# A change to a kernel

A Trainium2 kernel in raw Bass. Each change is traced through the code before it is run; then its result is given, and at the end why.

## The inputs

From the reference program:

~~~python
D_MODEL = 1024
BATCH = 1
SEQ = 256
DEPTH = 2
N_MIXERS = 2
N_A_LAYERS = (DEPTH + 1) // 2
N_B_LAYERS = DEPTH // 2
RMS_EPS = 1e-6
NEG_INF = -1e30
A_GROUPS = ((128, 1), (512, 4), (2048, 16))
A_N_GROUPS = len(A_GROUPS)
A_HEADS = 16
A_HEAD_DIM = D_MODEL // A_HEADS
A_WIDTH = A_HEADS * A_HEAD_DIM
A_IN_WIDTH = A_N_GROUPS * 3 * A_WIDTH
ROPE_THETA = 10000.0
B_HEADS = 4
B_KEY_DIM = D_MODEL // 2 // B_HEADS
B_VAL_DIM = D_MODEL // B_HEADS
B_QK_WIDTH = B_HEADS * B_KEY_DIM
B_V_WIDTH = B_HEADS * B_VAL_DIM
B_GATE_RANK = 16
B_GATE_TAU = 16.0
B_CHUNK = 64
B_IN_WIDTH = 2 * B_QK_WIDTH + 2 * B_V_WIDTH + 2 * B_GATE_RANK
FFN_HIDDEN = -(-8 * D_MODEL // (3 * 256)) * 256
DEPTH_2 = 1
CTX_LEN = 256
GRID_W = 64
ATTN_HEADS = 8
ATTN_KV_HEADS = 2
ATTN_GROUP = ATTN_HEADS // ATTN_KV_HEADS
HEAD_DIM = 128
ROPE_AXIS_DIM = HEAD_DIM // 2
Q_BLOCK = 128
GDN_HEADS = 8
GDN_DK = 128
GDN_DV = 128
GDN_CHUNK = 64
SHORT_CONV = 3
D_FF = 2816
FFN_CONV = 3
NORM_EPS = 1e-6
def setup_inputs(seed=0):
    out = dict(first_inputs(seed))
    for name, value in second_inputs(seed + 1).items():
        if name != "x":
            out[name + "_2"] = value
    return out
def setup_inputs(seed=0):
    import zlib
    import numpy as np
    out = dict(_drawn_inputs(seed))
    spreads = {}
    factors = {'a_q_norm': 8.0,
     'a_k_norm': 8.0,
     'b_gate_bias_f': 3.76,
     'b_gate_bias_b': 3.673,
     'b_out_norm': 15.504,
     'ctx_2': 19.087,
     'c_ctx_2': 10.196,
     'b_mod_2': 4.142,
     'q_norm_w_2': 200.0,
     'k_norm_w_2': 200.0,
     'a_log_2': 3.342,
     'gdn_norm_w_2': 41.039,
     'ffn_conv_b_2': 34.761}
    for name, (base, spread) in spreads.items():
        noise = np.random.default_rng([zlib.crc32(name.encode()), seed]).standard_normal(out[name].shape)
        drawn = base * np.exp(spread * noise) if base else spread * noise
        out[name] = jnp.asarray(drawn.astype(out[name].dtype))
    for name, factor in factors.items():
        out[name] = (out[name] * factor).astype(out[name].dtype)
    return out
~~~

## The kernel

This version passes the check below. Parts that the changes do not touch are left out, as marked.

~~~python
from contextlib import contextmanager
import concourse.bass as bass
from concourse import mybir
import numpy as np
F32 = mybir.dt.float32
F32R = mybir.dt.float32r
I32 = mybir.dt.int32
ALU = mybir.AluOpType
ACT = mybir.ActivationFunctionType
AX = mybir.AxisListType
P = 128
D = 1024
KT = D // P
# ... lines 14 to 16 left out
CW = 512
# ... lines 18 to 24 left out
CHUNK = 64
NCH = SEQ // CHUNK
FF = 2816
FT = FF // P
N_FFC = FF // 256
# ... lines 30 to 60 left out
    both = []
# ... lines 62 to 84 left out
        self.sem, self.by, self.n, self.counts = nc.alloc_semaphore("s_" + name), by, 0, newest
    def inc(self, ins):
        ins.then_inc(self.sem, 1)
        self.n += 1
        if self.counts:
            Signal.newest[self.by] = (self.sem, self.n)
# ... lines 91 to 136 left out
        i_ = act.activation(self.whi[:, h % NHI, k, :], self.raw[:, h % NRAW, k, :], ACT.Copy)
# ... lines 138 to 165 left out
def build(nc, ins, out, const_at, vec_at, row_at):
# ... lines 167 to 180 left out
    ps = nc.alloc_psum_tensor("ps", [P, 8, 512], F32)
# ... lines 182 to 185 left out
    grow = place("grow", [P, 2, D])
    gcol = place("gcol", [P, 2, KT])
# ... lines 188 to 209 left out
    class Carve:
        def __init__(self, start=0, end=arena_n, of=None, lead=0):
            self.at, self.end, self.lead = start, end + lead, lead
            self.of, self.zero = (wide, XS) if of is None else (of, 0)
        def __call__(self, *shape):
            n = int(np.prod(shape))
            at = self.zero + self.at + (GAP - self.lead if self.zero and self.at >= 0 else 0)
            v = self.of[:, at:at + n]
            self.at += n
            assert self.at <= self.end, (self.at, self.end)
            names = "abcdef"[:len(shape)]
            if len(shape) > 1:
                v = v.rearrange(f"p ({' '.join(names)}) -> p {' '.join(names)}", **dict(zip(names, shape)))
            return v
# ... lines 224 to 232 left out
    ident = const("ident")
    W = Weights(nc, raw, whi, wlo)
    class Stage:
        def __init__(self):
            self.upto = [Signal.newest[e] for e in ("pe", "act", "dve", "pool") if e in Signal.newest]
        def meet(self, eng):
            for sem, n in self.upto:
# ... lines 240 to 270 left out
    def chunk_feat(chunk, banks, both=False, blocks=range(4), keep=False, stage=None, seq=0, between=None):
# ... lines 272 to 294 left out
    def chunk_pairs(chunk, bank, x, between=None):
# ... lines 296 to 309 left out
    class Split:
# ... lines 311 to 326 left out
        def on_pe(self, groups=range(KT // 2)):
            for g in groups:
                for j in range(2):
                    for t in range(TT):
                        i_ = pe.transpose(ps[:, self.banks[g], (j * 2 + t) * P:(j * 2 + t + 1) * P], self.src(t, 2 * g + j), ident)
                xs_tr.inc(i_)
# ... lines 333 to 342 left out
        def on_act(self, groups=range(KT // 2)):
            for g in groups:
                hs = self.half(0, g)
                if self.shift is not None:
                    act.wait_ge(xs_mod.sem, self.mod0 + g + 1)
                    i_ = act.activation(hs, self.staged(g), ACT.Copy)
                else:
                    act.wait_ge(xs_tr.sem, self.tr0 + g + 1)
                    if self.scale is None and self.perm is None:
                        i_ = act.activation(hs, self.view(g), ACT.Copy)
                    else:
                        for k in range(2):
                            by = 1.0 if self.scale is None else self.scale[:, 2 * g + k:2 * g + k + 1]
                            i_ = act.activation(self.put(hs[:, k]), self.seen(self.view(g)[:, k]), ACT.Copy, scale=by)
                xs_hi.inc(i_)
        def on_dve(self, groups=range(KT // 2)):
            if self.shift is not None:
                for g in groups:
                    dve.wait_ge(xs_tr.sem, self.tr0 + g + 1)
                    for k in range(2):
                        kk = 2 * g + k
                        i_ = dve.tensor_scalar(self.staged(g)[:, k], self.view(g)[:, k], self.scale[:, kk:kk + 1],
                                               self.shift[:, kk:kk + 1], ALU.mult, ALU.add)
                    xs_mod.inc(i_)
            for g in groups:
                hs, ls = self.half(0, g), self.half(1, g)
                dve.wait_ge(xs_hi.sem, self.hi0 + g + 1)
                if self.shift is not None:
                    i_ = dve.tensor_tensor(ls, self.staged(g), hs.bitcast(F32), ALU.subtract)
                elif self.scale is None and self.perm is None:
                    i_ = dve.tensor_tensor(ls, self.view(g), hs.bitcast(F32), ALU.subtract)
                else:
                    for k in range(2):
                        if self.scale is None:
                            i_ = dve.tensor_tensor(self.put(ls[:, k]), self.seen(self.view(g)[:, k]), self.put(hs[:, k].bitcast(F32)),
                                                   ALU.subtract)
                        else:
                            i_ = dve.scalar_tensor_tensor(self.put(ls[:, k]), self.seen(self.view(g)[:, k]), self.scale[:, 2 * g + k:2 * g + k + 1],
                                                          self.put(hs[:, k].bitcast(F32)), ALU.mult, ALU.subtract)
                xs_lo.inc(i_)
    nw_raw = Signal(nc, "dma", "narrow_in")
    x_in = [rows_in, nw_raw]
    def first_norm(scale, chunk):
# ... lines 386 to 392 left out
        def on_act():
            act.wait_ge(vs.sem, vs.n)
            act.activation(small[:, 5:6], eps_col, ACT.Sqrt)
            for t in range(TT):
                act.wait_ge(x_in[t].sem, 16)
                as_.inc(act.activation(sq, resid[:, t, :], ACT.Square, scale=D ** -0.5, accum_out=st[:, t:t + 1]))
                act.wait_ge(as_.sem, as_.n)
                st_rt.inc(act.activation(st[:, t:t + 1], st[:, t:t + 1], ACT.Sqrt, bias=eps_col))
            W.hi(chunk[0])
            act.wait_ge(first_in.sem, first_in.n)
            split.on_act()
            W.hi(chunk[1])
        def on_dve():
            for t in range(TT):
                dve.wait_ge(st_rt.sem, rt0 + t + 1)
                vs.inc(dve.reciprocal(st[:, t:t + 1], st[:, t:t + 1]))
                dve.wait_ge(vs.sem, vs.n)
                dve.wait_ge(x_in[t].sem, 16)
                st_ready.inc(dve.tensor_scalar(xn[:, t, :], resid[:, t, :], st[:, t:t + 1], None, ALU.mult))
            W.lo(chunk[0])
            dve.wait_ge(first_in.sem, first_in.n)
            split.on_dve()
            W.lo(chunk[1])
        def on_pe():
            pe.wait_ge(first_in.sem, first_in.n)
            for _ in range(8):
                pe.matmul(ps[:, 0, 0:P], ident, ident, start=True, stop=True)
            for t in range(TT):
                pe.wait_ge(st_ready.sem, sc0 + t + 1)
                split.tile_on_pe(t)
            for _ in range(16):
                pe.matmul(ps[:, 0, 0:P], ident, ident, start=True, stop=True)
# ... lines 425 to 427 left out
    def last_tok(chunk, banks, seq, behind=None):
        for t, b in enumerate(banks):
            for s, half in enumerate(chunk):
# ... lines 431 to 433 left out
                for k in range(HK):
                    kk, t0 = s * HK + k, t * P
                    i_ = mm3(ps[:, b, :], xh(kk, t0, t0 + P, seq), xl(kk, t0, t0 + P, seq), wh[:, k, :], wl[:, k, :], kk == 0, kk == KT - 1)
# ... lines 437 to 440 left out
            if behind is not None:
                behind[t]()
# ... lines 443 to 447 left out
    class Norm:
        def __init__(self, start, scale, shift=None, perm=None, bank=0, to=None):
            c = Carve(start=start)
            self.bank, self.to = bank, to
# ... lines 452 to 454 left out
        def on_act(self, t, at):
            act.wait_ge(added.sem, at)
            as_.inc(act.activation(self.sq, resid[:, t, :], ACT.Square, scale=D ** -0.5, accum_out=self.st[:, t:t + 1]))
            act.wait_ge(as_.sem, as_.n)
            st_rt.inc(act.activation(self.st[:, t:t + 1], self.st[:, t:t + 1], ACT.Sqrt, bias=eps_col))
            self.root[t] = st_rt.n
        def on_dve(self, t):
            dve.wait_ge(st_rt.sem, self.root[t])
            vs.inc(dve.reciprocal(self.st[:, t:t + 1], self.st[:, t:t + 1]))
            dve.wait_ge(vs.sem, vs.n)
            st_ready.inc(dve.tensor_scalar(self.xn[:, t, :], resid[:, t, :], self.st[:, t:t + 1], None, ALU.mult))
            self.ready[t] = st_ready.n
        def split(self, last, ahead=None):
            parts = Split(lambda t, k: self.xn[:, t, k * P:(k + 1) * P], 0, self.stage, self.scale, self.shift, self.perm, self.bank, to=self.to)
# ... lines 469 to 471 left out
            for t in range(TT):
                pe.wait_ge(st_ready.sem, self.ready[t])
                parts.tile_on_pe(t)
                if ahead is None:
                    keep_warm((self.bank + 4) % 8, (2, 2 if self.shift is None else 4)[t])
            W.hi(last)
            parts.on_act()
            if ahead is not None:
                ahead(1)
                W.lo(last)
                parts.on_dve()
            else:
                parts.on_dve()
                W.lo(last)
    class Deferred:
        def __init__(self, start, scale, to, r, rb, hi0):
            c = Carve(start=start)
# ... lines 489 to 494 left out
        def group_pe(self, g, tiles):
            for t in tiles:
                for j in range(2):
                    i_ = pe.transpose(ps[:, 4 + g % 2, (j * 2 + t) * P:(j * 2 + t + 1) * P], resid[:, t, (2 * g + j) * P:(2 * g + j + 1) * P], ident)
# ... lines 499 to 515 left out
        def rows_pe(self):
            pe.wait_ge(st_ready.sem, self.ready)
            for t in range(TT):
                i_ = pe.matmul(ps[:, 6, t * P:(t + 1) * P], self.r[:, t:t + 1].to_broadcast([P, P]), ident, start=True, stop=True)
            tile_ok.inc(i_)
            self.rows_at = tile_ok.n
        def on_act(self, nxt):
            assert xs_hi.n == self.hi0
            self.parts.on_act((0, 1))
            W.hi(nxt[1])
            self.parts.on_act((2, 3))
            W.hi(nxt[2])
            for t in range(TT):
                act.wait_ge(added.sem, self.at + t + 2)
                as_.inc(act.activation(self.sq, resid[:, t, :], ACT.Square, scale=D ** -0.5, accum_out=self.r[:, t:t + 1]))
                act.wait_ge(as_.sem, as_.n)
            st_rt.inc(act.activation(self.r, self.r, ACT.Sqrt, bias=eps_col))
            self.root = st_rt.n
        def on_dve(self, nxt):
            W.lo(nxt[1])
            self.parts.on_dve((2, 3))
            W.lo(nxt[2])
            dve.wait_ge(st_rt.sem, self.root)
            st_ready.inc(dve.reciprocal(self.r, self.r))
            self.ready = st_ready.n
# ... lines 541 to 544 left out
    def first_rows(chunk, bank, t, seq, rows):
# ... lines 546 to 549 left out
        for k in rows:
            i_ = mm3(ps[:, bank, :], xh(k, t * P, (t + 1) * P, seq), xl(k, t * P, (t + 1) * P, seq), wh[:, k, :], wl[:, k, :], k == 0, False)
        return i_
    def second_rows(chunk, bank, t, seq, rows):
# ... lines 554 to 556 left out
        for k in rows:
            mm3(ps[:, bank, :], xh(HK + k, t * P, (t + 1) * P, seq), xl(HK + k, t * P, (t + 1) * P, seq), wh[:, k, :], wl[:, k, :], False, False)
    def add_product(chunks, b0, b1, seq, nxt, norm, gate=None, tmp=None, rows=range(HK)):
        a0, deferred = added.n, isinstance(norm, Deferred)
        def on_pe():
            chunk_tok(chunks[0], (b0, b0 + 1), (2 * seq, 2 * seq + 1), (1,), rows=rows)
            last_tok(chunks[1], (b1, b1 + 1), seq, (norm.early_pe, norm.tile_0_pe) if deferred else None)
        def on_act():
            for h in (*chunks[1], nxt[0]):
                W.hi(h)
            if deferred:
                norm.on_act(nxt)
                return
            for t in range(TT):
                norm.on_act(t, a0 + t + 1)
# ... lines 572 to 604 left out
        return on_pe, on_act, on_dve
    nw_hi = Signal(nc, "act", "narrow_hi")
    nw_lo, nw_out = Signal(nc, "dve", "narrow_lo"), Signal(nc, "pe", "narrow_out")
    def narrow(srcs, raw_, halves, bank, n, m=32, seq=0):
# ... lines 609 to 613 left out
        def on_act():
            act.wait_ge(nw_raw.sem, n_in)
            nw_hi.inc(act.activation(halves[:, 0], raw_, ACT.Copy))
        def on_dve():
            dve.wait_ge(nw_raw.sem, n_in)
            dve.wait_ge(nw_hi.sem, lo_at)
            nw_lo.inc(dve.tensor_tensor(halves[:, 1], raw_, halves[:, 0].bitcast(F32), ALU.subtract))
        def on_pe():
            pe.wait_ge(nw_lo.sem, lo_at)
            wait_xs(0)
            wait_xs(1)
            for k in range(KT):
                if n == SEQ:
                    rh, rl = xs[:, 2 * seq, k, :], xs[:, 2 * seq + 1, k, :]
                else:
                    rh, rl = xs[:, 0:4:2, k, :], xs[:, 1:4:2, k, :]
                i_ = mm3(ps[0:m, bank, 0:n], halves[:, 0, k, :], halves[:, 1, k, :], rh, rl, k == 0, k == KT - 1)
            nw_out.inc(i_)
        return on_load, on_act, on_dve, on_pe, out_at
    ff_y0, ff_act, ff_hi = (Signal(nc, "act", "ffn_" + n) for n in ("mid", "act", "hi"))
    ff_y, ff_val, ff_lo = (Signal(nc, "dve", "ffn_" + n) for n in ("conv", "val", "lo"))
    DOWN = ((0, (HK, HK)), (8, (HK, HK)), (16, (HK, 2)))
    def ffn(up, down, nxt, norm, conv=None, gate=None, beside=None, at_=None, ahead=None, mod=None, x=xf, pre=None):
        c = Carve(end=HID)
        tmp, val = c(2, 2, SEQ), c(2, 2, SEQ)
        yb = c(2, 4, SEQ) if conv is not None else None
# ... lines 640 to 647 left out
        def tap(ci, q, t):
            return conv[:, q // 2, t, ci * 2 + q % 2:ci * 2 + q % 2 + 1]
        def on_pe():
            for ci in range(N_FFC):
                if ci >= 2:
                    pe.wait_ge(ff_val.sem, v0 + ci - 1)
                if mod is not None:
                    mod.on_pe(ci)
                chunk_pairs(up[ci], 2 * (ci % 2), x, {(0, 0): pre.tile_1_pe, (1, 1): pre.rows_pe} if pre is not None and ci == 0 else None)
            for n in range(2):
                if n and beside is not None:
                    beside.on_pe(1)
                for j, (k0, nks) in enumerate(DOWN):
                    if n and j == 2:
                        break
                    if n == 0:
                        pe.wait_ge(ff_lo.sem, l0 + min(k0 // 2 + HK, N_FFC))
                    if mod is not None and (n or j):
                        mod.on_pe(N_FFC + 3 * n + j)
                    for s, half in enumerate(down[n][j]):
# ... lines 668 to 671 left out
                        if (n, j, s) == (0, 0, 0) and (beside is not None or mod is not None):
                            pe.wait_ge(ff_val.sem, v0 + N_FFC)
                            if beside is not None:
                                beside.on_pe(0)
                            if mod is not None:
                                mod.on_pe(N_FFC)
            if mod is not None:
                mod.on_pe(N_FFC + 5, last=True)
# ... lines 680 to 697 left out
        def on_act():
            at_.meet(act)
            for ci in range(N_FFC):
                par, g0 = ci % 2, 2 * (ci % 2)
                blocks = ps[:, g0:g0 + 2, :].rearrange("p b (q n) -> p (b q) n", q=2)
                if conv is None or ci == 0:
# ... lines 704 to 712 left out
                elif conv is None:
                    ff_act.inc(act.activation(tmp[:, par, :, :], blocks[:, 0:2], ACT.Silu))
                else:
# ... lines 716 to 718 left out
                    if ci + 1 < N_FFC:
# ... lines 720 to 722 left out
                    if ci + 1 < N_FFC:
                        W.hi(order[ci + 1][1])
                act.wait_ge(ff_val.sem, v0 + ci + 1)
                ff_hi.inc(act.activation(hid[:, 0, ci * 2:ci * 2 + 2, :], val[:, par, :, :], ACT.Copy))
            for i, chunk in enumerate(order[N_FFC:]):
                if i in (1, 4) and beside is not None:
                    beside.on_act(i // 4)
# ... lines 730 to 736 left out
        def on_dve():
            at_.meet(dve)
            for ci in range(N_FFC):
                par, g0 = ci % 2, 2 * (ci % 2)
                blocks = ps[:, g0:g0 + 2, :].rearrange("p b (q n) -> p (b q) n", q=2)
                if conv is None or ci == 0:
# ... lines 743 to 752 left out
                if conv is not None:
# ... lines 754 to 763 left out
                    if ci + 1 < N_FFC:
# ... lines 765 to 771 left out
                if conv is not None and ci + 1 < N_FFC:
# ... lines 773 to 777 left out
                if mod is not None:
                    mod.on_dve(ci)
            rest = order[N_FFC:]
            for n in range(2):
                for i, chunk in enumerate((rest[:3], rest[3:])[n]):
                    if i == 1 and beside is not None:
                        beside.on_dve(n)
                    for h in chunk:
                        W.lo(h)
                    if mod is not None:
                        mod.on_dve(N_FFC + 3 * n + i, last=n == 1 and i == 2)
# ... lines 789 to 821 left out
        on_pe()
        on_act()
        on_dve()
        if not deferred:
            norm.split(*nxt[1:], **({} if ahead is None else {"ahead": ahead}))
    md_sil = Signal(nc, "act", "mod_silu", False)
    md_in = [Signal(nc, "dma", f"mod_in{i}") for i in range(2)]
# ... lines 829 to 835 stand in the diff
        md_sil.inc(act.activation(sil[:, 1, :], vcol("c_ctx"), ACT.Silu))
    class Modulation:
        def __init__(self, chunks, shares, lat, ctx):
            slots = len(shares)
            self.chunks, self.at_, self.slots = chunks, Stage(), slots
            self.half = mod_half
            self.sums, self.bank = [lat, ctx], {}
            self.sil = small[:, 8:8 + 2 * KT].rearrange("p (q k) -> p q k", q=2)
            passes = [(j, s, q) for j in chunks for s in range(2) for q in range(2 if j < MOD_BOTH else 1)]
            cut = [-(-len(passes) * sum(shares[:i]) // sum(shares)) for i in range(slots + 1)]
            self.turns = [passes[a:b] for a, b in zip(cut, cut[1:])]
            ends = {j: max(i for i, t in enumerate(self.turns) for x in t if x[0] == j) for j in chunks}
            self.ends = [[j for j in chunks if ends[j] == i] for i in range(slots)]
            dve.wait_ge(md_sil.sem, 1)
# ... lines 850 to 855 stand in the diff
                for s in range(2):
                    h = 2 * j + s
                    if h - 2 >= 2 * self.chunks[0]:
# ... lines 859 to 865 stand in the diff
                dve.wait_ge(md_in[s].sem, 16 * (j + 1))
                if s == 0 and j >= self.chunks[0] + 2:
                    dve.wait_ge(md_cols.sem, j - 1)
                if s:
                    dve.wait_ge(md_read.sem, 2 * j + 1)
                for k in range(HK):
                    by = self.sil[:, q, s * HK + k:s * HK + k + 1]
                    if s or k:
                        dve.wait_ge(vs.sem, vs.n)
                        i_ = dve.scalar_tensor_tensor(a, self.half[:, s, k], by, a, ALU.mult, ALU.add)
                    else:
                        i_ = dve.tensor_scalar(a, self.half[:, s, k], by, None, ALU.mult)
                    if k < HK - 1:
                        vs.inc(i_)
                if q == (1 if j < MOD_BOTH else 0):
                    md_read.inc(i_)
# ... lines 882 to 888 stand in the diff
                self.bank[j] = 7 if i < N_FFC else 0
                for b in range(4):
                    for q in range(2 if j < MOD_BOTH else 1):
                        i_ = pe.matmul(ps[:, self.bank[j], 2 * b:2 * b + 2], self.sums[q][:, j % 2, b * P:(b + 1) * P],
                                       const("pick")[:, 15 - q:17 - q], start=q == 0, stop=q == (1 if j < MOD_BOTH else 0))
                md_cols.inc(i_)
        def out(self, j):
            which, k4 = j // 2, slice(4 * (j % 2), 4 * (j % 2) + 4)
            bias = vcol("b_mod")[:, which * KT + 4 * (j % 2):which * KT + 4 * (j % 2) + 4]
            src = ps[:, self.bank[j], 0:8].rearrange("p (k s) -> p k s", s=2)
            dve.wait_ge(md_cols.sem, j + 1)
            if which % 3 == 2:
                md_out.inc(dve.tensor_tensor(gcol[:, which // 3, k4], src[:, :, 0], bias, ALU.add))
            else:
                v_ = (0, 1, None, 2, 3)[which]
                md_out.inc(dve.scalar_tensor_tensor(modcol[:, v_, k4, :], src, 1.0 if v_ % 2 else 0.0, bc(bias, 2, 2), ALU.add, ALU.add))
# ... lines 905 to 907 left out
    class HeadNorm:
# ... lines 909 to 929 left out
        def on_act(self, u, x):
            self.squares(u, x)
            self.root(u)
# ... lines 933 to 958 left out
        def on_dve(self, u, x, sin):
            self.sums(u)
            self.scale_and_sin(u, x, sin)
# ... lines 962 to 979 left out
    def layer_a(chunks, out_chunks, nxt, norm):
        c = Carve(lead=16)
# ... lines 982 to 988 left out
        c = Carve(-256, 0)
        r1, r2 = c(16), c(16)
        c = Carve(-XS // 2, 0)
        qz = [c(6, P) for _ in range(3)]
        kT = [c(6, P) for _ in range(2)]
        c = Carve(-XS // 2, 0)
# ... lines 995 to 1003 left out
        use, evac = [], []
# ... lines 1005 to 1031 left out
        def on_pe():
# ... lines 1033 to 1037 left out
            def piece(j, t, s):
# ... lines 1039 to 1045 left out
                for k in range(HK):
                    kk = s * HK + k
                    i_ = mm3(ps[:, bank_of(j, t), :], xh(kk, t * P, (t + 1) * P), xl(kk, t * P, (t + 1) * P),
                             wh[:, k, :], wl[:, k, :], kk == 0, kk == KT - 1)
                if t:
                    W.used.inc(i_)
            def transposed(p, i):
# ... lines 1053 to 1060 left out
                for j in range(4):
                    n = 4 * i + j
                    i_ = pe.transpose(ps[:, 4, j * P:(j + 1) * P], q_k[:, n // 6, n % 6 // 2, n % 2, p * P:(p + 1) * P], ident)
# ... lines 1064 to 1079 left out
            def transposes(u):
# ... lines 1081 to 1083 left out
                for j in range(4):
                    i_ = pe.transpose(ps[:, 2, j * P:(j + 1) * P], E[:, u % 2, j * P:(j + 1) * P], ident)
# ... lines 1086 to 1101 left out
            for u in range(N_U):
# ... lines 1103 to 1121 left out
                if u in turn_at:
# ... lines 1123 to 1126 left out
                    split.on_pe((g,))
# ... lines 1128 to 1136 left out
            split.on_pe((3,))
# ... lines 1138 to 1140 left out
        def on_act():
# ... lines 1142 to 1144 left out
            def values_out(j):
                g, kind, half = A_ORDER[j]
                to = vv[:, g, :, half * CW:(half + 1) * CW]
                if half:
                    for t in range(TT):
                        i_ = act.activation(to[:, t], x_of(j)[t], ACT.Copy)
                else:
                    i_ = act.activation(to, x_of(j), ACT.Copy)
# ... lines 1153 to 1162 left out
            def right(p):
                act.wait_ge(aa_tp.sem, 3 * p + 3)
                aa_k.inc(act.activation(kT[p % 2][:, 2:6, :], ps[:, 4, :].rearrange("p (a b) -> p a b", b=P), ACT.Copy))
# ... lines 1166 to 1177 left out
            for u in range(N_U):
# ... lines 1179 to 1198 left out
                aa_et2.inc(act.activation(ET, ps[:, 2, :], ACT.Copy))
# ... lines 1200 to 1271 left out
        def on_pool():
            at_.meet(pool)
            pool.wait_ge(rows_in.sem, rows_at)
            for j in range(2):
                for g in range(NG):
                    for t in range(TT):
                        pool.tensor_tensor(tabs[:, 0, g, j, t, :], cosv[:, t, :], gains[:, j, g, :], ALU.mult)
                        for s_ in range(2):
                            o_, i_ = slice(s_ * 32, s_ * 32 + 32), slice(32 - s_ * 32, 64 - s_ * 32)
                            last = pool.tensor_tensor(tabs[:, 1, g, j, t, o_], sinv[:, t, o_], gains[:, j, g, i_], ALU.mult)
            gs.inc(last)
# ... lines 1283 to 1286 left out
        on_pe()
# ... lines 1288 to 1298 left out
    class GateWeights:
        def __init__(self):
            w_in = ins["b_w_in"][0]
            c = Carve(start=B_EARLY + 2 * KT * 2 * GLA_RANK)
            wz = c(KT, 2 * GLA_RANK)
# ... lines 1304 to 1314 left out
        def on_pe(self, n):
            pass
        def on_act(self, n):
            if n == 0:
                self.hi()
        def on_dve(self, n):
            if n == 0:
                self.lo()
    def layer_b(chunks, out_chunks, nxt_chunk, norm, gw, pre):
        c = Carve()
# ... lines 1325 to 1342 left out
        last = [b4[:, 0, :, CHUNK - 1], b4[:, 1, :, 0]]
        r_sq, r_dv = small[:, 0:2], small[:, 2:4]
        def project_pe():
            pe.wait_ge(md_out.sem, MOD_A)
# ... lines 1347 to 1366 left out
        def project_act():
# ... lines 1368 to 1371 left out
            lb_evac.inc(act.activation(qT, ps[:, 0:4, 0:SEQ], ACT.Copy, scale=GLA_DK ** -0.5))
# ... lines 1373 to 1379 left out
            lb_evac.inc(act.activation(kT_, ps[:, 0:4, 0:SEQ], ACT.Copy))
            act.wait_ge(as_.sem, as_.n)
            lb_ln.inc(act.activation(t2, t2, ACT.Ln, bias=1.0))
            for j in range(4):
# ... lines 1384 to 1391 left out
                for t in range(TT):
                    i_ = act.activation(o_[:, t], ps[:, (4 + 2 * j) % 8 + t, :], ACT.Copy if j < 2 else ACT.Silu,
                                        scale=(r_sq if j < 2 else pre.r)[:, t:t + 1])
                lb_evac.inc(i_)
                if j == 1:
                    W.hi(later[4][0])
                    act.wait_ge(lb_e3.sem, 1)
                    for d in range(2):
                        act.activation(dec[:, d, :], last[d], ACT.Exp)
# ... lines 1401 to 1412 left out
        def project_dve():
# ... lines 1414 to 1453 left out
            for d in range(2):
                i_ = dve.tensor_tensor(e34[:, d], bc(last[d], 2, CHUNK), b4[:, d], ALU.subtract)
# ... lines 1456 to 1466 left out
        def left_pe(h):
            qd, kd, ke = qd_[h % 3], kd_[h % 2], ke_[h % 2]
            pe.wait_ge(lb_qk.sem, h + 1)
            for d in range(2):
                for t in range(TT):
                    i_ = pe.transpose(ps[:, 0, (2 * d + t) * P:(2 * d + t + 1) * P], ke[:, d, t * P:(t + 1) * P], ident)
# ... lines 1473 to 1480 left out
        def right_act(h):
# ... lines 1482 to 1486 left out
            for q in range(2):
                rr = slice(64 * q, 64 * q + 64)
                i_ = act.activation(kt[q][rr].rearrange("p a b c -> p (a b c)"), ps[rr, 0, :], ACT.Copy)
# ... lines 1490 to 1503 left out
        c = Carve(-XS // 2, 0)
        S = c(2, NCH, GLA_DV)
# ... lines 1506 to 1513 left out
        def heads_pe():
            for h in range(GLA_HEADS):
# ... lines 1516 to 1543 left out
                if h:
# ... lines 1545 to 1547 left out
                    split.on_pe((h - 1,))
# ... lines 1549 to 1552 left out
            split.on_pe((GLA_HEADS - 1,))
# ... lines 1554 to 1614 left out
            split.on_dve((GLA_HEADS - 1,))
            prod_dve()
        heads_pe()
        heads_act()
        heads_dve()
# ... lines 1620 to 1625 stand in the diff
            self.ctx, self.st, self.sq, self.xn, stage = ctx, c(8), c(D), c(TT, D), c(4, 512)
            kept = list(xs_want)
            self.split = Split(lambda t, k: self.xn[:, t, k * P:(k + 1) * P], 1, stage, modcol[:, 1, :, 1], modcol[:, 0, :, 1], bank=0)
            xs_want[:] = kept
# ... lines 1630 to 1641 stand in the diff
                self.split.on_pe()
        def on_act(self, n):
# ... lines 1644 to 1651 stand in the diff
                act.wait_ge(as_.sem, as_.n)
            st_rt.inc(act.activation(self.st[:, 0:TT], self.st[:, 0:TT], ACT.Sqrt, bias=eps_col))
        def on_dve(self, n):
            if n:
                self.split.on_dve()
                return
            dve.wait_ge(st_rt.sem, self.rt0 + 1)
            vs.inc(dve.reciprocal(self.st[:, 0:TT], self.st[:, 0:TT]))
            dve.wait_ge(vs.sem, vs.n)
            for t in range(TT):
                i_ = dve.tensor_scalar(self.xn[:, t, :], self.ctx[:, t, :], self.st[:, t:t + 1], None, ALU.mult)
            st_ready.inc(i_)
# ... lines 1664 to 1675 left out
    def attention_2(chunks, nxt, after, o, raw0):
        c = Carve(end=arena_n - 2048 - 4 * SEQ)
# ... lines 1678 to 1730 left out
        def on_pe():
# ... lines 1732 to 1737 left out
            for g in range(KV2):
                for t in range(NT2):
                    i_ = pe.transpose(ps[:, g, t * P:(t + 1) * P], k[:, t, g * HD2:(g + 1) * HD2], ident)
# ... lines 1741 to 1769 left out
        def q_transposes(g):
# ... lines 1771 to 1773 left out
            for t in range(TT):
                for h in range(GROUP2):
                    i_ = pe.transpose(ps[:, 4 * (1 - g) + t, h * P:(h + 1) * P], q[:, t, g * CW + h * P:g * CW + (h + 1) * P], ident)
# ... lines 1777 to 1784 left out
        def transposes(u):
# ... lines 1786 to 1789 left out
            for j in range(NT2):
                i_ = pe.transpose(ps[:, 4 + par, j * P:(j + 1) * P], E[:, par, j * P:(j + 1) * P], ident)
# ... lines 1792 to 1803 left out
        def on_act():
# ... lines 1805 to 1812 left out
            c2_v.inc(act.activation(v, ps[:, 0:4, 256:512], ACT.Copy))
# ... lines 1814 to 1824 left out
            for u in range(16):
                if u < 15:
                    exponentials(u + 1)
                if u == 2:
                    W.wait_used(act, nxt[1])
                    as_.inc(act.activation(raw0.rearrange("p (b h) n -> p b (h n)", b=2), ps[:, 0:2, :], ACT.Copy))
# ... lines 1831 to 1833 left out
                c2_etv.inc(act.activation(ET[:, u % 2, :], ps[:, 4 + u % 2, :], ACT.Copy))
# ... lines 1835 to 1890 left out
        on_pe()
# ... lines 1892 to 1895 left out
    gi_z, gi_conv, gi_zf, gi_zl = (Signal(nc, "dve", "gdn_" + n) for n in ("conv_left", "conv", "gates", "lengths"))
# ... lines 1897 to 1899 left out
    gs_ss, gs_rows, gs_ends, gs_x, gs_sc = (Signal(nc, "dve", "gdn_" + n) for n in ("len_sums", "log_rows", "ends", "left", "columns"))
    def gdn_scalars(G, cols_, c, zf, zl, t1, t2):
# ... lines 1902 to 1909 left out
        def on_pe():
            pe.wait_ge(gi_conv.sem, 5)
            for t in range(NT2):
                i_ = pe.transpose(ps[:, 0, 16 * t:16 * t + 16], zl[0:16, t * P:(t + 1) * P], ident[0:16, 0:16])
            gs_len.inc(i_)
            pe.wait_ge(gs_beta.sem, 1)
            pe.wait_ge(gs_rows.sem, 1)
            for t in range(NT2):
                i_ = pe.transpose(ps[:, 1, t * P:(t + 1) * P], G[:, t * P:(t + 1) * P], ident)
            gs_cols.inc(i_)
            pe.wait_ge(gs_ends.sem, 1)
            gs_gl.inc(pe.matmul(ps[:, 2, 0:64], ones[0:64, :], E[0:64].rearrange("p d h t -> p (d h t)"), start=True, stop=True))
            keep_warm(3, 4)
# ... lines 1923 to 1938 left out
        def dve_1():
# ... lines 1940 to 1955 left out
            for d in range(2):
                r = slice(32 * d, 32 * d + 32)
                ends = G[r, P - 1::P] if d == 0 else G[r, 0::P]
                i_ = dve.tensor_tensor(E[r, d], bc(ends, 1, GDN_HEADS), bc(ident[r, 32 * d:32 * d + GDN_HEADS], 2, NT2), ALU.mult)
# ... lines 1960 to 1986 left out
        return on_pe, act_1, act_2, dve_1, dve_2, dve_3
    def gdn_inputs(chunks, qkv, G, cols_, raw0):
        c = Carve(start=24 * 512, end=GATES)
# ... lines 1990 to 1992 left out
        wz = wz_.rearrange("p (k n) -> p k n", k=KT)
# ... lines 1994 to 2011 left out
        def on_pe():
            for ci in range(1, 6):
                if ci >= 2:
                    pe.wait_ge(gi_conv.sem, ci - 1)
                if ci == 5:
                    pe.wait_ge(gi_zf.sem, 1)
                    pe.wait_ge(gi_zl.sem, 1)
                if ci < 5:
                    chunk_feat(chunks[ci], range(4 * (ci % 2), 4 * (ci % 2) + 4), both=ci >= 2, stage=at_ if ci == 1 else None)
                if ci == 4:
                    pe.wait_ge(gi_conv.sem, 4)
                    nar_pe()
                    for g in range(8):
                        pe.wait_ge(gi_sq.sem, g + 1)
                        w = CW if g < 4 else SEQ
                        for j in range(2):
                            n = 2 * pairs[g] + j
                            i_ = pe.matmul(ps[0:16, 7, 0:w], pick[:, 15 - n:31 - n], sq[:, g % 2, j, 0:w], start=(n == 8), stop=(n == 7))
                        gi_len.inc(i_)
            gi_len.inc(chunk_feat(chunks[5], (4, 5), True, (0, 1), keep=True))
            chunk_feat(chunks[5], (6, 7), True, (2, 3))
            sc_pe()
# ... lines 2034 to 2112 left out
    def gdn_heads(qkv, G, cols_, masks, o, K, XN, XT, PT, t0, prep, rec, ring, ahead):
# ... lines 2114 to 2154 left out
        def on_pe():
# ... lines 2156 to 2296 left out
        done = [a.rearrange("p h t n -> p (h t n)") for a in (K[0], XN[0])]
        Rl, D1l, D2l = ([done[j // 2][:, (j % 2) * 1024 + q * CW:(j % 2) * 1024 + (q + 1) * CW] for q in range(2)] for j in range(3))
        def on_act():
# ... lines 2300 to 2359 left out
            def outputs():
                for s in range(8):
# ... lines 2362 to 2366 left out
                    for j, d, h, ph, t, T in chain(8 + s):
                        i_ = act.activation(slot(D1l[s % 2], j), slot(ps[:, 2 + s % 2, :], j), ACT.Copy, scale=dd[:, d, h, T:T + 1])
                        if s < 4:
                            i_ = act.activation(slot(D2l[s % 2], j), slot(ps[:, 2 + s % 2, :], j), ACT.Copy, scale=dk[:, d, h, T:T + 1])
                    gr_d.inc(i_)
                    q = s - 1
                    if 0 <= q < 4:
                        act.wait_ge(gr_o.sem, q + 1)
                        for j, d, h, ph, t, T in chain(8 + q):
                            i_ = act.activation(o[:, T, h * P:(h + 1) * P], slot(ps[:, 6 + q % 2, :], j), ACT.Copy, scale=rq[:, h, T:T + 1])
# ... lines 2377 to 2390 left out
        def on_dve():
# ... lines 2392 to 2433 left out
            def first(Gn):
                ph, hs, Ts, off = gi(Gn)
                dve.wait_ge(gp_m1.sem, Gn + 1)
                gp_x.inc(dve.tensor_tensor(XT[ph][:, hs], m4(ident), XT[ph][:, hs], ALU.subtract))
# ... lines 2438 to 2560 left out
        on_pe()
# ... lines 2562 to 2566 left out
    def layer_c(akv, z_chunks, pa, pd, outs, qkv_chunks, nxt, norm):
        attn = Carve(start=arena_n - 2048)(TT, D)
        raw0 = Carve(start=arena_n - 2048 - 4 * SEQ)(4, SEQ)
        attention_2(akv, qkv_chunks[0], qkv_chunks[1], attn, raw0)
        c = Carve()
# ... lines 2572 to 2575 left out
        def slots(raw_=None, hi=None):
            at = (first_z + raw_) % NRAW if hi is None else NRAW + (first_z + hi) % NHI
            return Carve(at * HALF, (at + 1) * HALF, spare)
        K, PT = ([KP[j], slots(2 + j)(GDN_HEADS, TT, P)][::1 - 2 * j] for j in range(2))
        XN = [c(GDN_HEADS, TT, P), slots(hi=2)(GDN_HEADS, TT, P)]
        cols_ = [c(2, GDN_HEADS, NT2) for _ in range(6)] + [c(GDN_HEADS, NT2), c(GDN_HEADS, TT)]
        G = c(CW)
        gdn_inputs(qkv_chunks, qkv, G, cols_, raw0)
        to_x = Carve(-XS // 2, 0)
# ... lines 2585 to 2590 left out
        c = Carve()
# ... lines 2592 to 2602 left out
        W.hold[z_chunks[0][0]].upto = [(gp_n.sem, 8), (gp_m1.sem, 8), (gr_kd.sem, 8), (gr_q.sem, 4)]
        W.hold[z_chunks[0][1]].upto = [(gl_z.sem, 2 * N_LS)]
        W.hold[z_chunks[1][0]].upto = [(gr_kd.sem, 12)]
        four = [*pd, *pa]
        later = [*z_chunks[1:], pd[0]]
        behind = [pd[1], pa[0], pa[1], outs[0]]
# ... lines 2609 to 2614 left out
        prod_pe, prod_act, prod_dve = add_product(outs, 4, 6, 1, nxt, norm, grow[:, 0, :], z[:, :, 0:CW])
        prod = sq.rearrange("p (t n) -> p t n", t=TT)
        def gates_pe():
            xs_want[:] = [0, 0]
            for j in range(6):
# ... lines 2620 to 2623 left out
                if j == 5:
                    pe.wait_ge(c3_ev.sem, 4)
                    pe.wait_ge(c3_o.sem, 1)
                    split_g.on_pe()
                chunk_tok(z_chunks[j], (2 * (j % 4), 2 * (j % 4) + 1))
            pe.wait_ge(xs_lo.sem, lo_g)
            split_a.on_pe()
            xs_want[:] = want_g
            for j in range(4):
# ... lines 2633 to 2637 left out
                if j == 3:
                    chunk_tok(four[j], (6, 7), (0, 1), (0,))
                    pe.wait_ge(c3_o.sem, 2)
                    split_y.on_pe((0, 1))
# ... lines 2642 to 2647 left out
            split_y.on_pe((2, 3))
            W.used.inc(first_rows(outs[0], 5, 1, 1, range(HK)))
            prod_pe()
        def gates_act():
# ... lines 2652 to 2666 left out
            for j in range(4):
                W.hi(behind[j][0])
                if j == 3:
                    split_y.on_act((0, 1))
                W.hi(behind[j][1])
            split_y.on_act((2, 3))
            prod_act()
        def gates_dve():
# ... lines 2675 to 2696 left out
            for j in range(4):
                n = j % 2
                W.lo(behind[j][0])
                if j == 3:
                    split_y.on_dve((0, 1))
                W.lo(behind[j][1])
# ... lines 2703 to 2720 left out
    def weights():
# ... lines 2722 to 2724 left out
        def ffn_chunks(up, down):
            ups = [add(gate_up(up, c_)) for c_ in range(N_FFC)]
# ... lines 2727 to 2740 left out
        n["ffn_c"] = ffn_chunks(ins["w_up_2"][0], ins["w_down_2"][0])
        return n
    assert const_at["ident"] == (0, P)
# ... lines 2744 to 2746 left out
    a_norm = vcol("attn_norm").rearrange("p (l k) -> p l k", k=KT)
    f_norm = vcol("ffn_norm").rearrange("p (l k) -> p l k", k=KT)
    N = weights()
    x_load, x_act, x_dve, x_pe = first_norm(a_norm[:, 0, :], N["a_in"][0])
# ... lines 2751 to 2759 left out
    for e in (pe, act, dve, pool):
        e.wait_ge(consts_in.sem, consts_in.n)
    silu_columns()
    to_a = Deferred(4096, f_norm[:, 0, :], xg, small[:, 0:2], Carve(start=4608)(SEQ), xs_hi.n + 4)
# ... lines 2764 to 2770 stand in the diff
                   lambda hi0: Deferred(0, f_norm[:, 1, :], xg, small[:, 0:2], Carve(start=8704)(SEQ), hi0), gw, to_b)
    ctx = Carve(start=HID - TT * D)(TT, D)
# ... lines 2773 to 2779 stand in the diff
    layer_c(N["akv"], N["z"], N["pa"], N["pd"], N["out"], N["qkv"], N["ffn_c"][0][0],
            Norm(24 * CW + 64, modcol[:, 3, :, 0], modcol[:, 2, :, 0], to=xf))
    conv = vcol("ffn_conv").rearrange("p (a t n) -> p a t n", a=2, t=4)
    class FinalNorm:
        def __init__(self):
            c = Carve(start=7168)
# ... lines 2786 to 2789 left out
        def on_act(self, t, at):
            act.wait_ge(added.sem, at)
            as_.inc(act.activation(self.sq, resid[:, t, :], ACT.Square, scale=D ** -0.5, accum_out=self.st[:, t:t + 1]))
            act.wait_ge(as_.sem, as_.n)
            st_rt.inc(act.activation(self.st[:, t:t + 1], self.st[:, t:t + 1], ACT.Sqrt, bias=eps_col))
            self.root[t] = st_rt.n
        def on_dve(self, t):
            dve.wait_ge(st_rt.sem, self.root[t])
            vs.inc(dve.reciprocal(self.st[:, t:t + 1], self.st[:, t:t + 1]))
            dve.wait_ge(vs.sem, vs.n)
            dve.wait_ge(rows_in.sem, self.rows_at)
            final.inc(dve.scalar_tensor_tensor(self.o[:, t, :], resid[:, t, :], self.st[:, t:t + 1], self.gain, ALU.mult, ALU.mult))
        def split(self):
            pass
    final = Signal(nc, "dve", "result")
# ... lines 2805 to 2811 stand in the diff
                W.hold[h].meet(sp)
            W.load(h)
        for t in range(TT):
            sp.wait_ge(final.sem, t + 1)
            stored.inc_dma(sp.dma_start(out[0, t * P:(t + 1) * P, :], last_norm.o[:, t, :]))
# ... lines 2817 to 2830 left out
def kernel(**inputs):
# ... lines 2832 to 2835 left out
    conv = np.concatenate([g["ffn_conv_w_2"][0], g["ffn_conv_b_2"]], 0)
    conv = conv.reshape(4, 2, FT, P).transpose(3, 1, 0, 2).reshape(P, -1)
# ... lines 2838 to 2842 left out
    vecs, vec_at = pack([
# ... lines 2844 to 2846 left out
        ("ffn_conv", conv), ("gdn_conv", gdn_conv), ("gdn_rows", gdn_rows), ("b_mod", by_partition(g["b_mod_2"]))])
# ... lines 2848 to 2852 left out
    arrays.update(consts=consts, vecs=vecs, rows=rows, a_mask=attention_masks(), gdn_masks=inverse_masks())
# ... lines 2854 to 2859 left out
~~~

## The check

Each version is built for the chip and then run in the instruction-level simulator with its race detector on. The run must end, and the outputs must be finite and agree with the reference within bounds. A version can fail by a data race, a semaphore race, a deadlock, NaN or inf, wrong values, a read of memory that it has not written, or a refusal by the build. The simulator fills memory that was never written with NaN and refuses most reads of bytes that still belong to an earlier tile.

## Change 1, to the kernel above

~~~diff
--- before.py
+++ after.py
@@ -829,7 +829,7 @@
     md_read, md_out = (Signal(nc, "dve", "mod_" + n) for n in ("read", "out"))
     md_cols = Signal(nc, "pe", "mod_cols")
     w_mod = ins["w_mod_2"][0]
-    MOD_BOTH, MOD_A = 4, 7
+    MOD_BOTH, MOD_A = 4, 6
     def silu_columns():
         sil = small[:, 8:8 + 2 * KT].rearrange("p (q k) -> p q k", q=2)
         act.activation(sil[:, 0, :], vcol("c"), ACT.Silu)
@@ -850,6 +850,13 @@
             self.load()
         def done(self, i, last):
             return [j for e in (self.ends[i:] if last else self.ends[i:i + 1] if i >= 0 else ()) for j in e]
+        def late(self, i, behind, last):
+            early = 2 if behind == 3 else 3
+            gone = {j for k in range(N_FFC) for j in self.done(k - early, False)}
+            gone |= {j for k in range(N_FFC, i) for j in self.upto(k - behind)}
+            return [j for j in (self.chunks if last else self.upto(i - behind)) if j not in gone]
+        def upto(self, i):
+            return [j for e in self.ends[:max(i + 1, 0)] for j in e]
         def load(self):
             self.at_.meet(pool)
             for j in self.chunks:
@@ -859,7 +866,7 @@
                         pool.wait_ge(md_read.sem, h - 1)
                     md_in[s].inc_dma(pool.dma_start(self.half[:, s], w_mod[s * HK * P:(s + 1) * HK * P, j * CW:(j + 1) * CW].rearrange("(k p) n -> p k n", p=P)))
         def on_dve(self, i, last=False):
-            for j in self.done(i - 2, last):
+            for j in self.done(i - 2, last) if i < N_FFC else self.late(i, 3, last):
                 self.out(j)
             for j, s, q in self.turns[i] if i < self.slots else ():
                 a = self.sums[q][:, j % 2]
@@ -882,7 +889,7 @@
                 else:
                     vs.inc(i_)
         def on_pe(self, i, last=False):
-            for j in self.done(i - 3, last):
+            for j in self.done(i - 3, last) if i < N_FFC else self.late(i, 2, last):
                 pe.wait_ge(md_read.sem, 2 * j + 2)
                 if j:
                     pe.wait_ge(md_out.sem, j)
@@ -1620,6 +1627,25 @@
         heads_pool()
         return norm
     mg_bc, mg_out = Signal(nc, "pe", "mod_gates_spread"), Signal(nc, "act", "mod_gates_out")
+    def gate_row_pe(g):
+        pe.wait_ge(md_out.sem, (MOD_A, 12)[g])
+        for k in range(KT):
+            i_ = pe.matmul(ps[:, 2 * g + k // 4, (k % 4) * P:(k % 4 + 1) * P], gcol[:, g, k:k + 1].to_broadcast([P, P]),
+                           ident, start=True, stop=True)
+        mg_bc.inc(i_)
+    def gate_row_act(g):
+        act.wait_ge(mg_bc.sem, g + 1)
+        mg_out.inc(act.activation(grow[:, g, :], ps[:, 2 * g:2 * g + 2, :].rearrange("p b n -> p (b n)"), ACT.Copy))
+    class LastGate:
+        def on_pe(self, n):
+            if n == 0:
+                gate_row_pe(1)
+        def on_act(self, n):
+            if n == 0:
+                gate_row_act(1)
+        def on_dve(self, n):
+            if n == 0:
+                dve.wait_ge(mg_out.sem, 2)
     class ContextNorm:
         def __init__(self, ctx):
             c = Carve(start=2 * 2 * 2 * SEQ + TT * CW)
@@ -1630,12 +1656,7 @@
             self.rt0, self.sc0 = st_rt.n, st_ready.n
         def on_pe(self, n):
             if n == 0:
-                pe.wait_ge(md_out.sem, 12)
-                for g in range(2):
-                    for k in range(KT):
-                        i_ = pe.matmul(ps[:, 2 * g + k // 4, (k % 4) * P:(k % 4 + 1) * P], gcol[:, g, k:k + 1].to_broadcast([P, P]),
-                                       ident, start=True, stop=True)
-                mg_bc.inc(i_)
+                gate_row_pe(0)
             else:
                 pe.wait_ge(mg_out.sem, 1)
                 pe.wait_ge(st_ready.sem, self.sc0 + 1)
@@ -1644,8 +1665,7 @@
             if n:
                 self.split.on_act()
                 return
-            act.wait_ge(mg_bc.sem, 1)
-            mg_out.inc(act.activation(grow.rearrange("p g d -> p (g d)"), ps[:, 0:4, :].rearrange("p b n -> p (b n)"), ACT.Copy))
+            gate_row_act(0)
             act.wait_ge(first_in.sem, first_in.n)
             for t in range(TT):
                 as_.inc(act.activation(self.sq, self.ctx[:, t, :], ACT.Square, scale=D ** -0.5, accum_out=self.st[:, t:t + 1]))
@@ -2764,7 +2784,7 @@
     layer_a(N["a_in"], N["a_out"], (*N["ffn_a"][0][0], N["ffn_a"][0][1][0]), to_a)
     ffn_stage = Stage()
     gw = GateWeights()
-    mod = Modulation(range(MOD_A), [4] * N_FFC + [5] * 4, Carve(start=6152)(2, CW), Carve(start=5120)(2, CW))
+    mod = Modulation(range(MOD_A), [0] + [1] * (N_FFC - 1) + [2] * 5, Carve(start=6152)(2, CW), Carve(start=5120)(2, CW))
     to_b = Deferred(3072, a_norm[:, 1, :], xs[:, 2:4], small[:, 6:8], Carve(start=4864)(SEQ), xs_hi.n)
     ffn(*N["ffn_a"], (*N["b_in"][0], N["b_in"][1][0]), to_b, beside=gw, at_=ffn_stage, mod=mod, x=xg, pre=to_a)
     to_f = layer_b(N["b_in"], N["b_out"], (*N["ffn_b"][0][0], N["ffn_b"][0][1][0]),
@@ -2773,7 +2793,7 @@
     ctx_stage = Stage()
     ctx_stage.meet(act)
     first_in.inc_dma(act.dma_start(ctx, ins["ctx_2"][0].rearrange("(t p) d -> p t d", p=P)))
-    mod = Modulation(range(MOD_A, 12), [1] * 8, Carve(start=3072)(2, CW), None)
+    mod = Modulation(range(MOD_A, 12), [0] + [1] * (N_FFC + 1), Carve(start=3072)(2, CW), None)
     cn = ContextNorm(ctx)
     ffn(*N["ffn_b"], N["akv"][0], Norm(3072, modcol[:, 1, :, 0], modcol[:, 0, :, 0], bank=4), beside=cn,
         ahead=lambda s: context_first(N["akv"][0], cn.split, s), mod=mod, x=xg, pre=to_f)
@@ -2805,7 +2825,7 @@
     last_norm, last_stage = FinalNorm(), Stage()
     last_stage.meet(act)
     last_norm.load()
-    ffn(*N["ffn_c"], (), last_norm, conv, grow[:, 1, :])
+    ffn(*N["ffn_c"], (), last_norm, conv, grow[:, 1, :], beside=LastGate())
     def on_sync():
         for h in range(len(W.src)):
             if h in W.hold:
~~~

### Trace

1. The hunks, in order.
- `MOD_A` goes from 7 to 6. It feeds `project_pe`'s `md_out` wait and both chunk ranges.
- `late` and `upto` are new schedule helpers on `self.ends`.
- `on_dve` uses `late(i, 3, last)` from i = 11.
- `on_pe` uses `late(i, 2, last)` from i = 11.
- `gate_row_pe`, `gate_row_act` and `LastGate` are new: banks `2 * g` and `2 * g + 1`, `mg_bc`, `mg_out`, `grow[:, g]`.
- `ContextNorm.on_pe(0)` and `on_act(0)` now spread only gate 0. The PE wait drops from `md_out` 12 to 6.
- The first `Modulation` has 16 slots, shares 0, ten 1s, five 2s.
- The second has 13 slots, shares 0 then twelve 1s, over chunks 6 to 11.
- The last `ffn` gets `beside=LastGate()`.

2. First modulation, N_FFC = 11. Chunks 0 to 3 take 4 passes each and chunks 4 and 5 take 2, so 20 passes against a share sum of 20. Slot 0 is empty, slots 1 to 10 take one pass, slots 11 to 15 two. Chunks 0 to 5 end in slots 4, 8, 11, 13, 14, 15. Every pass is placed.

3. Does `late` skip or repeat a chunk? On PE, chunk 0 goes at i = 7. At i = 11, `upto(9)` is {0, 1} and `gone` is {0}, giving [1]. Then 13 gives [2], 15 gives [3], and 16 with `last` gives [4, 5]. On DVE, out(0) is at i = 6, out(1) at 10, out(2) at 14, and [3, 4, 5] at 16. Each chunk appears once, in order, on both engines.

4. Can these waits form a cycle? PE chunk 2 at 13 needs `md_read` 6 (DVE slot 11) and `md_out` 2 (DVE index 10). PE chunk 3 at 15 needs `md_read` 8 (slot 13) and `md_out` 3 (start of DVE index 14). DVE chunk 5 at slot 15 needs `md_cols` 4, from PE index 15, which stands before the `down[1][1]` matmuls. At 16, out(3) gives `md_out` 4, PE chunk 4 gives `md_cols` 5, out(4) gives `md_out` 5, and PE chunk 5 follows. The one delicate pair is out(1) on DVE at 10 against PE at 11. Whether lines 668 to 671 consume a half that DVE has not yet split is not shown. The old cuts, ceil(22·4i/64), put chunk 2's last pass in slot 8, so the same pair of waits stood at the same two places and completed; the untouched lines therefore permit it. No cycle is visible.

5. Counts after `MOD_A` = 6. `which = j // 2`, so chunks 4 and 5 are which 2 and fill `gcol[:, 0]`; `md_out` is then 6. `project_pe` waits for 6, and `gate_row_pe(0)` for 6, so gate 0's columns are complete. Gate 1 is which 5, chunks 10 and 11, and its wait of 12 covers them. DVE's passes wait `16 * (j + 1)` on `md_in[s]`; chunk 6 needs 112 after six earlier loads per half, which is exact.

6. Second modulation. Chunks 6 to 11 have j ≥ MOD_BOTH, so 2 passes each, 12 in all. Slot i takes pass i − 1 for i = 1 to 12. Chunks 6 to 11 end in slots 2, 4, 6, 8, 10, 12. `None` as the context sums is never indexed, since only q = 0 occurs.
PE: chunks 6, 7, 8 at i = 5, 7, 9. At 11, `upto(9)` is {6, 7, 8, 9} less {6, 7, 8}, giving [9]. At 12 comes [10], at 14 [11].
DVE: outs 6, 7, 8, 9 at i = 4, 6, 8, 10, then 10 at 13 and 11 at 15. PE chunk 11 at 14 needs `md_read` 24 (slot 12) and `md_out` 11 (DVE index 13). The counts meet.

7. What does moving chunk 9 to i = 11 do to its bank? The line is `self.bank[j] = 7 if i < N_FFC else 0`, so chunk 9 writes `ps[:, 0, 0:8]`. Under the old shares, ten passes over eight slots ended by slot 7, so PE finished at i = 10 in bank 7. Bank 0 is newly used by this modulation.

8. Who else holds bank 0 there? In `ffn.on_pe`, at (n, j, s) = (0, 0, 0), the order is `pe.wait_ge(ff_val.sem, v0 + N_FFC)`, `beside.on_pe(0)`, `mod.on_pe(N_FFC)`. `beside` is `ContextNorm`, and its call is `gate_row_pe(0)`. For g = 0 that writes `ps[:, 2 * g + k // 4, ...]`, banks 0 and 1 across all 512 columns, then increments `mg_bc` to 1. ACT answers in `gate_row_act(0)`: `act.wait_ge(mg_bc.sem, g + 1)`, then `act.activation(grow[:, g, :], ps[:, 2 * g:2 * g + 2, :]...)`, a read of the whole of banks 0 and 1.

9. Does anything keep PE's next write behind that read? Between `mg_bc.inc(i_)` and chunk 9's first matmul, PE performs `pe.wait_ge(md_read.sem, 20)` and `pe.wait_ge(md_out.sem, 9)`. The first is met by DVE in slot 8, the second by out(8) at DVE index 8. Both are DVE signals from the up phase, independent of ACT's gate read. `mg_out` is the signal on the read itself, and PE waits for it only in `ContextNorm.on_pe(1)`, at the start of n = 1. The complete `on_pe` head is printed, so no unseen wait stands there. Chunk 9's four matmuls into columns 0 to 7 of bank 0 are therefore unordered with ACT's read of the same bytes.

10. Could the read have finished earlier anyway? ACT needs `mg_bc` = 1, which fires on PE's matmul just before chunk 9, and `beside.on_act(0)` is reached only at i = 1 of the rest. PE has its operands already. The Trainium skill's PSUM page says that TensorE and ScalarE on one bank and quadrant at once collide, with guarding needed per bank. Chunk 10 at i = 12 writes bank 0 too, again before `mg_out` is awaited. If PE wins, columns 0 to 7 of gate 0's row hold modulation sums instead.

11. Was this harmless in the first `ffn`? There `beside` is `gw`, whose `on_pe` is `pass`, so bank 0 has no gate row; `ff_val` at 11 frees the up blocks. That case holds.

12. `LastGate` in `ffn_c`: PE writes banks 2 and 3 after `ff_val` reaches `v0 + N_FFC`; with no `mod`, nothing of a modulation follows. ACT copies to `grow[:, 1]` on `mg_bc` 2, and DVE waits `mg_out` 2 at n = 0. Its use as gate comes later. Both counts match. Bank use in lines 668 to 697 is not shown.

13. Weighing: the schedules cover every chunk and no deadlock shows. The fault is in the second `ffn`: chunk 9's columns land in bank 0 right behind gate 0's spread, while ACT's copy of banks 0 and 1 is ordered only after the spread and never before the overwrite. It needs no rare timing. The race detector should report it ahead of any comparison of the spoiled gate columns.

Verdict before the run: it fails with a data race (chance of passing: 4 in 100).

### Result

The version failed with a data race.

~~~text
PsumBankConflict: PSUM bank conflict (core 0): Activation READ(ps) and the earlier PE WRITE(ps) both use PSUM bank 0, partitions 0-31, and nothing orders them: the earlier instruction is PE instruction #4600 and engine Activation is only synchronized with PE instructions through #4596.
Prior Instruction I-7693 :  PE Matmult out=[dt.float32@ps_set+6:[[4096, 128], [1, 2]]] in=[dt.float32@cst_50_set+399:[[2335, 128], [1, 2]], dt.float32@wide_66_set+12288:[[31864, 128], [1, 128]]] start_tensor_calc=True stop_tensor_calc=True tile_size=(128, 128) tile_position=(0, 0)  update:S[s_mod_cols]++1
Current Instruction I-8119 : ACT Activation wait:S[s_mod_gates_spread]>=1 out=[dt.float32@grow_53_set:[[2048, 128], [1, 1024]]] in=[dt.float32@ps_set:[[4096, 128], [1, 1024]], 0, 1, 0] func=ActivationFunctionType.Copy  update:S[s_mod_gates_out]++1
~~~

## Trying a fix

Steps 7 to 10 found this: I-7693 is the bank 0 matmul into `s_mod_cols`, and I-8119 is ACT's `gate_row_act(0)` copy, synchronized only through PE #4596, not #4600. The second share list must end every chunk before i = 11, keeping bank 7.

~~~diff
--- before.py
+++ after.py
@@ -2794,5 +2794,5 @@
     ctx_stage.meet(act)
     first_in.inc_dma(act.dma_start(ctx, ins["ctx_2"][0].rearrange("(t p) d -> p t d", p=P)))
-    mod = Modulation(range(MOD_A, 12), [0] + [1] * (N_FFC + 1), Carve(start=3072)(2, CW), None)
+    mod = Modulation(range(MOD_A, 12), [1] * 8, Carve(start=3072)(2, CW), None)
     cn = ContextNorm(ctx)
     ffn(*N["ffn_b"], N["akv"][0], Norm(3072, modcol[:, 1, :, 0], modcol[:, 0, :, 0], bank=4), beside=cn,
~~~

Twelve passes over eight slots end chunks 6 to 11 in slots 0, 2, 3, 4, 6, 7, so PE writes columns at i = 3 to 10, all in bank 7. This also keeps chunks 10 and 11 away from `ContextNorm.on_pe(1)`, which a wait on `mg_out` alone would leave exposed. No pass needs PE more than one index ahead, as in the old schedule. The remaining risk is the unproved `LastGate`, whose hidden bank use has not been reached. Chance of passing: 80 in 100.

The patched version passed the check.

The pass confirms that no listed race or deadlock remains in the simulator; it was not run on a chip. The patch cures the fault: gate 0's spread now follows the last columns. Its share list is the one from before the change, so it gives up spreading the second modulation into the down phase; `MOD_A = 6`, the split gates and the first modulation's new shares stay, and `late` still serves the first. "must end every chunk before i = 11" is too strong: another bank, with the later bank uses ordered and the sums kept out of `ContextNorm`'s SBUF range, could also serve. No other printed place shows the slip.

## Why change 1 failed

The deciding rule, from the check and the Trainium skill's PSUM page: two engines on one bank and quadrant must be ordered, and ACT's wait for the spread orders its read only behind the spread, not ahead of the PE writes that follow. Before the change, ten passes over eight slots kept this modulation's columns in bank 7, ahead of the spread. A chip would be harmed: a possible collision error, or gate columns overwritten before they are copied.

The trace in hindsight. Steps 7 to 9 decided it and hold. The forecast before the run was right. Step 4's first-`ffn` pair rested on left-out lines, and step 12 left banks 2 and 3 in the last `ffn` open; the passing run settles both for the check.

Step 6 stopped at counts and missed a likely second fault, not run: `Carve(start=3072)` for the sums is also where `ContextNorm` starts (2048 + 1024 = 3072). The sums lived through slot 12 while ACT wrote `st` and `sq`. The patched version ends the passes in slot 7, and PE reads the last sums at i = 10, before the spread that ACT waits for.

To carry over. When a change moves work to another turn of a schedule, check the PSUM bank and SBUF range it uses there against those of the helpers that now run beside it. Where they overlap in a PSUM bank and quadrant, or in an SBUF range that at least one of them writes, some wait or chain of waits must order the two engines' accesses, or the work needs a bank or range of its own.
